# One layer: gated recurrence, causal convolution, routed experts, per-layer gated input

A Trainium2 kernel in raw Bass, and a series of changes to it. Each change is traced through the code, then its result is given.

The kernel takes 256 prompt tokens and 32 sample tokens through one layer: a gated recurrence and a 31-tap convolution, an output projection added to `X2`, a routed set of experts, and a gated per-layer input held in `ple3`. The sync queue streams weights into a ring of six slots; the tensor queue writes matmuls and transposes into the eight banks of `ps`; ScalarE and VectorE empty the banks into `arena` and other SBUF buffers. The output projection is made in two parts per bank of `X_BANK`: `out_first` sums chunks 0 to 3, and later `row_block` calls add chunks 4 to 7. Each engine runs its own queue in the order written, and only counted semaphores such as `pl_mm`, `pl_ready`, `out_mm` and `mixc_ready` order the queues against each other.

## The inputs

The reference program's inputs, by name, type and shape:

~~~text
x_prompt: float32 [1, 256, 1024]
x_sample: float32 [1, 32, 1024]
state_hgrn: float32 [1, 1, 4, 128, 128]
cache_conv: float32 [1, 1, 30, 512]
p_prompt: float32 [1, 1, 256, 256]
p_sample: float32 [1, 1, 32, 256]
norm_mix: float32 [1, 1024]
w_in: float32 [1, 1024, 3072]
hgrn_lb_logits: float32 [2, 512]
hgrn_norm: float32 [1, 512]
conv_w: float32 [1, 31, 512]
conv_b: float32 [1, 512]
conv_ln_g: float32 [1, 512]
conv_ln_b: float32 [1, 512]
w_out: float32 [1, 1024, 1024]
norm_ffn: float32 [1, 1024]
w_router: float32 [1, 1024, 32]
b_router: float32 [1, 32]
w_gate_up: float32 [1, 32, 1024, 2048]
b_gate_up: float32 [1, 32, 2048]
w_down: float32 [1, 32, 1024, 1024]
b_down: float32 [1, 32, 1024]
w_ple: float32 [1, 256, 1024]
norm_ple: float32 [1, 1024]
w_ple_gate: float32 [1, 1024, 1024]
norm_final: float32 [1024]
~~~

## The kernel

This version passes the check below. Parts that the changes do not touch are left out, as marked.

~~~python
from contextlib import ExitStack
import numpy as np
import concourse.bass as bass
from concourse import mybir
ALU = mybir.AluOpType
ACT = mybir.ActivationFunctionType
F32 = mybir.dt.float32
BF16 = mybir.dt.bfloat16
I32 = mybir.dt.int32
U32 = mybir.dt.uint32
AX = mybir.AxisListType.X
P = 128
D = 1024
DC = D // P
NB = 3
SEQ, DEC = 256, 32
T = SEQ + DEC
ROWS = [P, P, DEC]
H, KD = 4, 128
W = H * KD
CW = 31
PAD = CW - 1
UP = PAD + SEQ + PAD + DEC
CV = UP - PAD
CH = 32
NCH = T // CH
HALVES = [16, 8, 4, 2, 1]
NLEV = len(HALVES) + 1
E = 32
TOPK = 4
SLOTS = 64
PAIRS = E // 2
OVER = 4
LIST = 24
MORE = SEQ * TOPK // SLOTS + DEC * TOPK // SLOTS
RING = 6
UNIT = 4096
LEAD = 9
PER = 12
EARLY = 5
FREE = 5
SMALL = 1080
EPS = 1e-6
LIMIT, ALPHA = 7.0, 1.702
TINY = 2.0 ** -64
C_ID, C_TRI, C_ONE, C_IOTA, C_MASK, C_EYE, C_OVER = 0, 128, 256, 384, 448, 640, 674
C_END = C_OVER + OVER * PAIRS
R_MIX, R_FFN, R_PLE, R_LB, R_CB, R_LG, R_LBI, R_HN, R_END = 0, 8, 16, 24, 32, 36, 40, 44, 48
R_XG = R_END + CW * H
# ... lines 50 to 65 left out
    def __init__(self, engine, semaphore):
        self.engine, self.semaphore, self.count = engine, semaphore, 0
    def inc(self, ins):
        ins.then_inc(self.semaphore, 1)
        self.count += 1
        return self.count
    def link(self, ins):
        self.engine.wait_ge(self.semaphore, self.inc(ins))
def convolve(V, own, chunks, taps, U, out, par, done, ready):
    for w in taps:
        for cc in chunks:
# ... lines 77 to 85 left out
            else:
                V.scalar_tensor_tensor(out=out[:, cc, 0:SEQ], in0=U[:, cc, w:w + SEQ], scalar=tap,
                                       in1=out[:, cc, 0:SEQ], op0=ALU.mult, op1=ALU.add)
                ins = V.scalar_tensor_tensor(out=out[:, cc, SEQ:T], in0=U[:, cc, w + CV - DEC:w + CV],
                                             scalar=tap, in1=out[:, cc, CV - DEC:CV], op0=ALU.mult, op1=ALU.add)
            if w < CW - 1:
                done[cc] = own.inc(ins)
            else:
                ins.then_inc(ready, 1)
def program(nc, a, o):
    with ExitStack() as ctx:
        def sb(name, cols, dt=F32):
            return ctx.enter_context(nc.sbuf_tensor(name, [P, cols], dt))
        def sem(name):
            return ctx.enter_context(nc.semaphore(name))
        ps = ctx.enter_context(nc.psum_tensor("ps", [P, 8, 512], F32))
# ... lines 102 to 112 left out
        def cs(at, n, rows=P):
            return cst[0:rows, at:at + n]
        ident, tri, ones = cs(C_ID, P), cs(C_TRI, P), cs(C_ONE, P)
        used = [0]
        def sm(n):
            used[0] += n
            assert used[0] <= SMALL, used[0]
            return small[:, used[0] - n:used[0]]
        def blocks(x, b=NB):
            return x.rearrange("p (b n) -> p b n", b=b)
# ... lines 123 to 135 left out
        ARENA = 15248
        arena = sb("arena", ARENA)
        at = [0]
        def ar(n):
            at[0] += n
            assert at[0] <= ARENA, at[0]
            return arena[:, at[0] - n:at[0]]
# ... lines 143 to 146 left out
        U = blocks(U_flat, H)
# ... lines 148 to 158 left out
        A_Q = DC * T
        A_CONV = A_Q + 3 * H * T + H * UP
        A_QD = A_CONV + H * CV
        A_ST = A_QD + 2 * H * T + NB * W
# ... lines 163 to 169 left out
        v, g = blocks(ple[:, 0:NB * W]), blocks(ple[:, NB * W:2 * NB * W])
        ple3, X2 = blocks(ple[:, :]), blocks(acc[:, :])
        lq, lk = xs[:, 0:H * T], xs[:, H * T:2 * H * T]
        og = blocks(arena[:, A_Q:A_Q + NB * W])
# ... lines 174 to 183 left out
        def h4(x):
            return blocks(x, H)
        at2 = [A_CONV]
        def ex(n):
            at2[0] += n
            assert at2[0] <= ARENA, at2[0]
            return arena[:, at2[0] - n:at2[0]]
# ... lines 191 to 207 left out
        def pcol(at, n):
            return par[:, at:at + n]
        def by_token(at, n, t):
            return par[:, at:at + n].unsqueeze(2).broadcast_to([P, n, t])
        S = {n: sem(n) for n in (
# ... lines 213 to 218 left out
            "lev_neg", "lev_exp", "lev_q", "lev_k", "lev_mm", "lev_done", "kdt_mm", "kdt_ready",
            "um_mm", "st_ready", "o_mm", "osq_ready", "gated", "hvar", "hsqrt", "mixa_ready", "mixa_mm", "mixa_copied",
            "conv_ready", "mean_mm", "csq_ready", "var_mm", "cvar",
            "csqrt", "cn_ready", "csig_ready", "mixc_ready", "tail_mm", "tail_ready",
            "out_mm", "x2_ready", "pl_mm", "xn2_ready", "xt2_mm", "lg_mm", "top_ready",
            "wexp", "msk_ready", "gat_ready", "pos_mm", "table_ready", "gT_mm", "wr_ready", "x2_lo", "x2_hi", "bias_ready", "zero_ready",
            "gw_zero",
            "unit_done", "oneh_ready", "sel_cur", "sel_ready", "selg_cur", "selg_ready",
            "gath_mm", "xt_ev", "gate_ready", "sig_ready", "up_ready", "gs_ready", "hid_ready", "hidt_mm",
            "hidt_ev", "y_ev", "gw_mm", "gw_ev", "comb_mm", "comb_add",
            "rs4_ready", "x3t_mm", "h3_ready", "pg_mm", "pg_sig", "x4_ready", "y_ready0", "y_ready1", "y_ready2",
            "y_scaled", "last_rstd", "out_done")}
        S["pl_ready"] = [sem(f"pl_ready{i}") for i in range(6)]
        full = [sem(f"ring_full{i}") for i in range(RING)]
        def slot(u):
            return ring[:, (u % RING) * UNIT:(u % RING + 1) * UNIT]
        block = ctx.enter_context(nc.Block())
        outs = {n: o[i] for i, n in enumerate(("yp", "ys", "sp", "cp", "ss", "cs"))}
        GROUPS = [1, 0, 5, 4, 2, 3]
        PROJ_DONE = [4, 8, 12, 16, 19, 22]
        O_BANK = (6, 7, 0)
        T3_BANK = (6, 7, 0, 1, 2, 3)
        PG_BANK = (4, 5, 6, 7, 0, 1)
        PL_BANK = (1, 2, 5, 7, 6, 7)
        PL_ORDER = (0, 1, 3, 2, 4, 5)
        X_BANK = ((1, 2), (5, 6), (7, 0))
        ROW_OF = [(a["x_prompt"], 0), (a["x_prompt"], P), (a["x_sample"], 0)]
        @block.sync
        def _(sp):
            for b in range(NB):
                src, r = ROW_OF[b]
                sp.dma_start(X2[0:ROWS[b], b, :], src[0, r:r + ROWS[b], :]).then_inc(S[f"x_in{b}"], 16)
            sp.dma_start(cst[:, :], a["consts"]).then_inc(S["cst_in"], 16)
            at_row = 0
            rows = par_rows[:, 0:P]
            for name, n in (("norm_mix", 8), ("norm_ffn", 8), ("norm_ple", 8), ("hgrn_lb_logits", 8),
                            ("conv_b", 4), ("conv_ln_g", 4), ("conv_ln_b", 4), ("hgrn_norm", 4)):
                sp.dma_start(rows[at_row:at_row + n, :],
                             a[name].rearrange("l (c p) -> (l c) p", p=P)).then_inc(S["par_in"], 16)
                at_row += n
            sp.dma_start(gain_rows, a["norm_ffn"].rearrange("l (k n) -> (l k) n", n=2 * P)).then_inc(S["par_in"], 16)
            sp.dma_start(par_rows[0:CW * H, P:2 * P],
                         a["conv_w"].rearrange("l w (c p) -> (l w c) p", p=P)).then_inc(S["par_in"], 16)
            def w_in(u, lo, hi, done):
                sp.dma_start(slot(u).rearrange("p (c n) -> p c n", c=DC)[:, :, lo:hi],
                             a["w_in"][0, :, GROUPS[u] * W + lo:GROUPS[u] * W + hi].rearrange(
                                 "(c p) n -> p c n", p=P)).then_inc(done, 16)
            w_in(0, 0, W // 2, S["w_in_head"])
            for r in range(3):
                sp.dma_start(braw[r * E:(r + 1) * E, :], a["b_gate_up"][0]).then_inc(S["raw_in"], 16)
            w_in(0, W // 2, W, full[0])
            for u in range(1, 6):
                w_in(u, 0, W, full[u])
            for n in range(2):
                u = 6 + n
                sp.wait_ge(S["proj_mm"], PROJ_DONE[u - RING])
                sp.dma_start(slot(u).rearrange("p (c n) -> p c n", c=DC),
                             a["w_out"][0, :, n * W:(n + 1) * W].rearrange("(c p) n -> p c n", p=P)
                             ).then_inc(full[u % RING], 16)
            sp.wait_ge(S["proj_mm"], PROJ_DONE[2])
            sp.dma_start(slot(8)[:, 0:2 * D].rearrange("p (c n) -> p c n", c=2),
                         a["w_ple"][0].rearrange("(c p) n -> p c n", p=P)).then_inc(full[8 % RING], 16)
            def expert_unit(j, pair2, k):
                if k < 8:
# ... lines 283 to 285 left out
                else:
                    e, r = (k - 8) // 2, k % 2 * 4 * P
                    src = a["w_down"][0, bass.ds(pair2 + e, 1), r:r + 4 * P, :].rearrange(
                        "o (p c) n -> p (o c n)", c=4)
                sp.dma_start(slot(LEAD + k), src).then_inc(full[(LEAD + k) % RING], 16)
            before = {0: ("proj_mm", PROJ_DONE[3]), 1: ("proj_mm", PROJ_DONE[4]), 2: ("proj_mm", PROJ_DONE[5]),
                      3: ("out_mm", 6), 4: ("out_mm", 6), 5: ("pl_mm", 6)}
            for k in range(PER):
                if k in before:
# ... lines 295 to 312 left out
            sp.dma_start(slot(LEAD)[:, 0:(DC - EARLY) * W].rearrange("p (c n) -> p c n", n=W),
                         a["w_ple_gate"][0, EARLY * P:D, W:2 * W].rearrange("(c p) n -> p c n", p=P)
                         ).then_inc(full[LEAD % RING], 16)
            sp.wait_ge(S["gath_mm"], steps * 2 + 2)
            sp.dma_start(nfin, a["norm_final"].rearrange("(o n) -> o n", o=1).broadcast_to([P, D])
# ... lines 318 to 324 left out
        def _(pe):
# ... lines 326 to 353 left out
            ROUND = (0, 3, 4, 5, 6, 7)
            reader = [(S["f_sig"], n + 1) for n in range(4)] + [(S["q_ready"], n + 1) for n in range(4)] + \
                     [(S["ubsig_ready"], n + 1) for n in range(4)] + [(S["u_ready"], n + 1) for n in range(4)]
            def free_bank(t):
                if t >= 6:
                    pe.wait_ge(*reader[t - 6])
                return ROUND[t % 6]
            def columns(u, part=range(4)):
                w = slot(u).rearrange("p (c n) -> p c n", c=DC)
                for cc in part:
                    if u == 0 and cc == 0:
                        pe.wait_ge(S["w_in_head"], 16)
                    elif cc == (2 if u == 0 else 0):
                        pe.wait_ge(full[u], 16)
                    bank = free_bank(4 * u + cc)
                    for k in range(DC):
# ... lines 370 to 372 left out
            def row_block(src, w, b, bank, ks, last, w_from=0):
                for k in ks:
                    if b < 2:
                        t = mm(ps[:, bank, :], src[:, k, b * P:(b + 1) * P], w[:, k - w_from, :],
                               start=(k == 0), stop=(k == last), skip_group_check=True)
                    else:
                        for q in range(4):
                            t = mm(ps[q * DEC:(q + 1) * DEC, bank, 0:P], src[:, k, SEQ:T],
                                   w[:, k - w_from, q * P:(q + 1) * P], start=(k == 0), stop=(k == last),
                                   tile_position=(0, q * DEC), skip_group_check=True)
                return t
            def level(l):
# ... lines 385 to 411 left out
            for b in range(NB):
# ... lines 413 to 417 left out
                t.then_inc(S["kdt_mm"], 1)
            pe.wait_ge(full[4], 16)
            for b in range(NB):
                bank = free_bank(16 + b)
# ... lines 422 to 456 left out
            outputs(0)
            pe.wait_ge(full[5], 16)
            wg = slot(5).rearrange("p (c n) -> p c n", c=DC)
            for i in range(1, NCH):
# ... lines 461 to 463 left out
                    row_block(hT, wg, b, bank, range(DC), DC - 1).then_inc(S["proj_mm"], 1)
                if i + 1 < NCH:
                    update(i + 1)
                outputs(i)
            def turn_outputs(b):
                n = ROWS[b]
                pe.wait_ge(S["mixa_ready"], b + 1)
                for c in range(4):
                    t = tr(ps[:, O_BANK[b], c * n:(c + 1) * n], og[0:n, b, c * P:(c + 1) * P], cs(C_ID, n, n))
                t.then_inc(S["mixa_mm"], 1)
            turn_outputs(0)
            turn_outputs(1)
            pe.wait_ge(S["g_ready"], NB)
            for s_, lo in enumerate((PAD + SEQ - PAD, UP - PAD)):
                for cc in range(H):
                    t = tr(ps[0:PAD, 3 + s_, cc * P:(cc + 1) * P], U[:, cc, lo:lo + PAD], ident)
            t.then_inc(S["tail_mm"], 1)
            pe.wait_ge(full[0], 32)
            pe.wait_ge(full[1], 32)
            wout = [slot(6 + n).rearrange("p (c n) -> p c n", c=DC) for n in range(2)]
            def out_first(b, halves=range(2)):
                if b == 0:
                    pe.wait_ge(S["st_ready"], NCH)
                pe.wait_ge(S["mixa_copied"], b + 1)
                for n in halves:
                    row_block(mixT, wout[n], b, X_BANK[b][n], range(4), DC - 1)
            out_first(0, [0])
            pe.wait_ge(S["tail_ready"], 2)
            pe.wait_ge(S["conv_ready"], H)
            for cc in range(H):
                t = mm(ps[:, 3, 0:T], ones, cacc[:, cc, 0:T], start=(cc == 0), stop=(cc == H - 1))
            t.then_inc(S["mean_mm"], 1)
            out_first(0, [1])
            pe.wait_ge(S["csq_ready"], 1)
            for cc in range(H):
                t = mm(ps[:, 4, 0:T], ones, csq[:, cc, :], start=(cc == 0), stop=(cc == H - 1))
            t.then_inc(S["var_mm"], 1)
            turn_outputs(2)
            out_first(1)
            out_first(2)
            wple = slot(8)[:, 0:2 * D].rearrange("p (c n) -> p c n", c=2)
            pTc = pT[:, :].rearrange("p (c t) -> p c t", c=2)
            def per_layer(i):
                n, b = divmod(i, NB)
                row_block(pTc, wple[:, :, n * W:(n + 1) * W], b, PL_BANK[i], range(2), 1).then_inc(S["pl_mm"], 1)
            TB = ((3, 4), (1, 2), (5, 6))
            def turn_rows(b):
                n = ROWS[b]
                pe.wait_ge(S["x2_ready"], 2 * b + 2)
                for c in range(DC):
                    t = tr(ps[:, TB[b][c // 4], (c % 4) * n:(c % 4 + 1) * n],
                           X2[0:n, b, c * P:(c + 1) * P], cs(C_ID, n, n))
                    if c % 4 == 3:
                        t.then_inc(S["xt2_mm"], 1)
            def router(b):
                n = ROWS[b]
                pe.wait_ge(S["x2_lo"], b + 1)
                pe.wait_ge(S["x2_hi"], b + 1)
                for k in range(DC):
                    t = mm(ps[0:n, 3, b * E:(b + 1) * E], hT[:, k, b * P:b * P + n], wr[:, k * E:(k + 1) * E],
                           start=(k == 0), stop=(k == DC - 1))
                t.then_inc(S["lg_mm"], 1)
            for b in range(NB):
                for n in range(2):
                    if b == 0 and n == 0:
                        for k in range(4, DC - 1):
                            pe.wait_ge(S["mixc_ready"], k - 3)
                            row_block(mixT, wout[n], b, X_BANK[b][n], [k], DC - 1)
                        pe.wait_ge(S["mixc_ready"], H)
                    ks = range(DC - 1 if b == 0 and n == 0 else 4, DC)
                    row_block(mixT, wout[n], b, X_BANK[b][n], ks, DC - 1).then_inc(S["out_mm"], 1)
                if b:
                    turn_rows(b - 1)
            pe.wait_ge(S["wr_ready"], 1)
            router(0)
            turn_rows(2)
            router(1)
            router(2)
            pe.wait_ge(full[2], 32)
            for i in PL_ORDER[:4]:
                per_layer(i)
            pe.wait_ge(S["msk_ready"], 1)
            mm(ps[:, 0, 0:4 * E], tri, msk4, start=True, stop=False, skip_group_check=True)
            for b2 in range(NB):
                t = mm(ps[:, 0, (b2 + 1) * E:4 * E].rearrange("p (b e) -> p b e", e=E), ones,
                       msk[:, b2, :].unsqueeze(1).broadcast_to([P, NB - b2, E]),
                       start=False, stop=(b2 == NB - 1), skip_group_check=True)
            t.then_inc(S["pos_mm"], 1)
            per_layer(4)
            pe.wait_ge(S["pl_ready"][3], 1)
            per_layer(5)
            G, PP, QQ = 0, 4, 6
            def gather(j):
                pe.wait_ge(S["sel_ready"], j + 1)
                for c in range(DC):
                    lo = 256 * (c // 2) + c % 2
                    for b in range(NB):
                        t = mm(ps[:, PP + c // 4, (c % 4) * P:(c % 4 + 1) * P],
                               xn2[0:ROWS[b], b, lo:lo + 255:2], sel[0:ROWS[b], b, :],
                               start=(b == 0), stop=(b == NB - 1), skip_group_check=True)
                    if c % 4 == 3:
                        t.then_inc(S["gath_mm"], 1)
            pe.wait_ge(S["xn2_ready"], NB)
            pe.wait_ge(S["pl_ready"][2], 1)
            gather(0)
            pe.wait_ge(S["gat_ready"], 1)
            for i in (0, 1, 4, 5):
                pe.wait_ge(S["pl_ready"][i], 1)
            for b in range(NB):
                t = tr(ps[0:E, 6, b * P:b * P + ROWS[b]], gat[0:ROWS[b], b, :], cs(C_ID, ROWS[b], ROWS[b]))
            t.then_inc(S["gT_mm"], 1)
            pe.wait_ge(S["bd_in"], 16)
            pe.wait_ge(S["bias_ready"], 1)
            def combine(j, b):
                if b == 0:
                    pe.wait_ge(S["gw_ev"], j + 1)
                    pe.wait_ge(S["y_ev"], j * 2 + 2)
                for n in range(2):
                    if b:
                        pe.wait_ge(S["comb_add"], j * 5 + (n + 1))
                    mm(ps[:, QQ + n, :], gw[:, b * P:(b + 1) * P],
                       ybuf[:, n * 512:(n + 1) * 512], start=True, stop=True).then_inc(S["comb_mm"], 1)
            def combine_sample(j):
                pe.wait_ge(S["comb_add"], j * 5 + 4)
                for n in range(2):
                    for q in range(4):
                        t = mm(ps[q * DEC:(q + 1) * DEC, QQ + 1, n * P:(n + 1) * P], gw[:, SEQ:T],
                               ybuf[:, n * 512 + q * P:n * 512 + (q + 1) * P], start=True, stop=True,
                               tile_position=(0, q * DEC), skip_group_check=True)
                t.then_inc(S["comb_mm"], 1)
            def step(j):
# ... lines 595 to 603 left out
                def landed(k):
                    u = LEAD + k
                    pe.wait_ge(full[u % RING], j * (16 * PER // RING) + 16 * (u // RING + 1))
                def gate_up(k):
                    landed(k)
# ... lines 609 to 619 left out
                def turn_hidden(e):
                    pe.wait_ge(S["hid_ready"], j * 2 + e + 1)
                    for r in range(4):
                        t = tr(ps[:, QQ + e, r * P:(r + 1) * P],
                               ubuf[:, 512 * e + r:512 * e + r + 509:4], ident)
                    t.then_inc(S["hidt_mm"], 1)
# ... lines 626 to 675 left out
            for i in range(6):
# ... lines 677 to 679 left out
                else:
                    for q in range(4):
                        t = mm(ps[q * DEC:(q + 1) * DEC, i, 0:P], gw[:, SEQ:T],
                               ybuf[:, n * W + q * P:n * W + (q + 1) * P], start=True, stop=True,
                               tile_position=(0, q * DEC))
                t.then_inc(S["comb_mm"], 1)
            for b in range(NB):
# ... lines 687 to 696 left out
            for b in range(NB):
# ... lines 698 to 700 left out
                if b == 0:
                    pe.wait_ge(full[LEAD % RING], steps * (16 * PER // RING) + 16 * (LEAD // RING + 1))
                row_block(h3T, late, b, PG_BANK[2 * b + 1], range(EARLY, DC), DC - 1, EARLY
                          ).then_inc(S["pg_mm"], 1)
        @block.scalar
        def _(act):
# ... lines 707 to 714 left out
            def square(n, b, junk):
                if b or n:
                    act.wait_ge(S["sq"], NB * n + b)
                fn(junk, X2[:, b, :], ACT.Square, accum_out=ss[:, b:b + 1]).then_inc(S["sq"], 1)
            def root(n, b):
                act.wait_ge(S["nvar"], NB * n + b + 1)
                fn(rstd[:, b:b + 1], rstd[:, b:b + 1], ACT.Sqrt).then_inc(S["nsqrt"], 1)
            def gate_chunks(dst, lo, hi, col):
                act.dma_start(dst[:, lo:hi, :], a["w_ple_gate"][0, lo * P:hi * P, col:col + W].rearrange(
                    "(c p) n -> p c n", p=P)).then_inc(S["gate_in"], 16)
# ... lines 725 to 734 left out
            ROUND = (0, 3, 4, 5, 6, 7)
            def rows_out(write, bank, b, n=0):
                if b < 2:
                    return write(slice(0, P), slice(n * W, (n + 1) * W), ps[:, bank, :])
                for q in range(4):
                    ins = write(slice(0, DEC), slice(n * W + q * P, n * W + (q + 1) * P),
                                ps[q * DEC:(q + 1) * DEC, bank, 0:P])
                return ins
            for cc in range(H):
# ... lines 744 to 756 left out
            def level(l):
                act.wait_ge(S["lev_neg"], l)
                fn(lev, lev, ACT.Exp).then_inc(S["lev_exp"], 1)
            def conv_gate(cc):
                act.wait_ge(S["proj_mm"], 8 + cc + 1)
                fn(h4(ubs)[:, cc, :], ps[:, ROUND[(8 + cc) % 6], 0:T], ACT.Sigmoid).then_inc(S["ubsig_ready"], 1)
# ... lines 763 to 791 left out
                act.wait_ge(S["hvar"], b + 1)
                fn(hrs[:, b * H:(b + 1) * H], hrs[:, b * H:(b + 1) * H], ACT.Sqrt).then_inc(S["hsqrt"], 1)
            act.wait_ge(S["tail_mm"], 1)
            for s_ in range(2):
                copy(tails[:, s_ * W:(s_ + 1) * W], ps[0:PAD, 3 + s_, :]).then_inc(S["tail_ready"], 1)
            act.dma_start(wr.rearrange("p (c e) -> p c e", c=DC),
                          a["w_router"][0].rearrange("(c p) e -> p c e", p=P)).then_inc(S["wr_in"], 16)
            act.wait_ge(S["st_ready"], NCH)
            act.dma_start(outs["sp"][0, 0].rearrange("h k v -> k h v"),
                          St[0].rearrange("p (h v) -> p h v", h=H)).then_inc(S["out_done"], 16)
            act.dma_start(outs["ss"][0, 0].rearrange("h k v -> k h v"),
                          So.rearrange("p (h v) -> p h v", h=H)).then_inc(S["out_done"], 16)
            act.wait_ge(S["tail_ready"], 2)
            act.dma_start(outs["cp"][0, 0], tails[:, 0:W]).then_inc(S["out_done"], 16)
            act.dma_start(outs["cs"][0, 0], tails[:, W:2 * W]).then_inc(S["out_done"], 16)
            act.wait_ge(S["mixa_mm"], NB)
            gate_chunks(gate0, FREE, DC, 0)
            gate_chunks(gate1, 0, 3, W)
            act.wait_ge(S["cvar"], 1)
            fn(croot, croot, ACT.Sqrt).then_inc(S["csqrt"], 1)
            def per_layer(i):
                n, b = divmod(i, NB)
                act.wait_ge(S["pl_mm"], PL_ORDER.index(i) + 1)
                rows_out(lambda rows, cols, x: copy(ple3[rows, b, cols], x), PL_BANK[i], b, n
                         ).then_inc(S["pl_ready"][i], 1)
            for cc in range(H):
                act.wait_ge(S["cn_ready"], cc + 1)
                fn(csq[:, cc, :], cacc[:, cc, 0:T], ACT.Sigmoid).then_inc(S["csig_ready"], 1)
            act.wait_ge(S["mixc_ready"], H)
            gate_chunks(gate1, 3, EARLY, W)
            act.wait_ge(S["out_done"], 64)
            act.dma_start(ybuf[0:E, :], a["b_down"][0]).then_inc(S["bd_in"], 16)
            def tokens_hi(b):
                n = ROWS[b]
                act.wait_ge(S["xt2_mm"], 2 * b + 2)
                copy(hT[:, 4:8, b * P:b * P + n], ps[:, ((3, 4), (1, 2), (5, 6))[b][1], 0:4 * n].rearrange(
                    "p (c t) -> p c t", c=4)).then_inc(S["x2_hi"], 1)
            def square_of(b):
                act.wait_ge(S["x2_ready"], 2 * b + 2)
                square(1, b, junk2)
            square_of(0)
            root(1, 0)
            tokens_hi(0)
            square_of(1)
            square_of(2)
            root(1, 1)
            tokens_hi(1)
            tokens_hi(2)
            root(1, 2)
            act.wait_ge(S["gated"], NB)
            for i in PL_ORDER[:4]:
                per_layer(i)
            act.wait_ge(S["top_ready"], 1)
            for b in range(NB):
                fn(wts[:, b, :], top[:, b, 0:TOPK], ACT.Exp, bias=ntop[:, b:b + 1],
                   accum_out=wsum[:, b:b + 1]).then_inc(S["wexp"], 1)
            per_layer(4)
            per_layer(5)
            act.wait_ge(S["lg_mm"], NB)
            gate_chunks(gate0, 0, FREE, 0)
            act.wait_ge(S["gT_mm"], 1)
            act.wait_ge(S["gw_zero"], 1)
            copy(gw[0:E, :], ps[0:E, 6, 0:T]).then_inc(S["gw_ev"], 1)
            def step(j):
                for n in range(2):
                    act.wait_ge(S["gate_ready"], j * 2 + (n + 1))
                    cols = slice(n * 512, (n + 1) * 512)
                    fn(sgm[:, cols], gbuf[:, cols], ACT.Sigmoid, scale=ALPHA).then_inc(S["sig_ready"], 1)
                    act.wait_ge(S["hidt_mm"], j * 2 + (n + 1))
                    copy(hidT[:, 4 * n:4 * n + 4, :],
                         ps[:, 6 + n, :].rearrange("p (c s) -> p c s", c=4)).then_inc(S["hidt_ev"], 1)
                for e in range(2):
# ... lines 864 to 880 left out
            def gate_rows(b):
                for n in range(2):
# ... lines 883 to 886 left out
                    else:
                        for q in range(4):
                            rows = slice(q * DEC, (q + 1) * DEC)
                            ins = fn(sg[0:DEC, b, n * W + q * P:n * W + (q + 1) * P], ps[rows, bank, 0:P],
                                     ACT.Sigmoid, scale=rs4[rows, 0:1])
                    ins.then_inc(S["pg_sig"], 1)
            def square_last(b):
                act.wait_ge(S["x4_ready"], 2 * b + 2)
                square(3, b, junk3)
# ... lines 896 to 936 left out
        def _(dve):
            V = nc.vector
            own = Own(dve, S["dve"])
            link = own.link
            def zero_rest(x):
                V.memset(x[DEC:64], 0.0)
                return V.memset(x[64:P], 0.0)
            zero_rest(X2[:, 2, :]).then_inc(S["zero_ready"], 1)
            V.memset(hss, 0.0)
            V.memset(msk4[:, NB * E:4 * E], 0.0)
            def mean(n, b):
                dve.wait_ge(S["sq"], NB * n + b + 1)
                V.tensor_scalar(rstd[:, b:b + 1], ss[:, b:b + 1], 1.0 / D, EPS, ALU.mult, ALU.add
                                ).then_inc(S["nvar"], 1)
            def invert(n, b):
                dve.wait_ge(S["nsqrt"], NB * n + b + 1)
                link(V.reciprocal(rstd[:, b:b + 1], rstd[:, b:b + 1]))
# ... lines 954 to 968 left out
            def columns_with_gain(dst, b, done, ready, banks, gain):
                for n in range(2):
                    t = ROWS[b]
                    dve.wait_ge(S[done], 2 * b + n + 1)
                    V.tensor_tensor(dst[:, 4 * n:4 * n + 4, b * P:b * P + t],
                                    ps[:, banks[2 * b + n], 0:4 * t].rearrange("p (c t) -> p c t", c=4),
                                    by_token(gain + 4 * n, 4, t), ALU.mult).then_inc(S[ready], 1)
# ... lines 976 to 1011 left out
            def level_q(l):
                dve.wait_ge(S["lev_exp"], l)
                if l >= 2:
                    dve.wait_ge(S["lev_mm"], l)
                else:
                    dve.wait_ge(S["bias_ready"], 1)
                V.tensor_tensor(lq, qf, lev, ALU.mult).then_inc(S["lev_q"], 1)
            def masked(l):
# ... lines 1020 to 1023 left out
                mask = cs(C_MASK + l * CH, CH)
                for lo, n, rows in ((0, 2, P), (2, 1, DEC)):
                    dst = (score if l == 0 else stmp)[0:rows, lo:lo + n]
                    ins = V.tensor_tensor(dst, raw[0:rows, lo:lo + n],
# ... lines 1028 to 1033 left out
                V.tensor_tensor(score[:, 0:2], score[:, 0:2], stmp[:, 0:2], ALU.add)
                V.tensor_tensor(score[0:DEC, 2], score[0:DEC, 2], stmp[0:DEC, 2], ALU.add
                                ).then_inc(S["lev_done"], 1)
            exponents(1)
# ... lines 1038 to 1051 left out
            for cc in range(H):
# ... lines 1053 to 1055 left out
                V.tensor_tensor(U[:, cc, PAD:PAD + SEQ], ps[:, bank, 0:SEQ], h4(ubs)[:, cc, 0:SEQ], ALU.mult)
                V.tensor_tensor(U[:, cc, UP - DEC:UP], ps[:, bank, SEQ:T], h4(ubs)[:, cc, SEQ:T], ALU.mult
                                ).then_inc(S["u_ready"], 1)
            dve.wait_ge(S["pt_ready"], 1)
            dve.wait_ge(S["u_ready"], H)
            taps_done = {}
            def taps(lo, hi):
                convolve(V, own, range(H), range(lo, hi), U, cacc, par, taps_done, S["conv_ready"])
# ... lines 1064 to 1080 left out
            def gate(b):
# ... lines 1082 to 1085 left out
                else:
                    for q in range(4):
                        x = g[0:DEC, b, q * P:(q + 1) * P]
                        ins = V.tensor_tensor(x, ps[q * DEC:(q + 1) * DEC, bank, 0:P], x, ALU.mult)
                ins.then_inc(S["g_ready"], 1)
            def gated(b):
                n = ROWS[b]
                mine = hrs[:, b * H:(b + 1) * H]
                dve.wait_ge(S["osq_ready"], b + 1)
                V.tensor_scalar(mine, hss[:, b * H:(b + 1) * H], 1.0 / KD, EPS, ALU.mult, ALU.add
                                ).then_inc(S["hvar"], 1)
                V.tensor_tensor(og[0:n, b, :], og[0:n, b, :], g[0:n, b, :], ALU.mult).then_inc(S["gated"], 1)
            def over_root(b):
                n = ROWS[b]
                mine = hrs[:, b * H:(b + 1) * H]
                dve.wait_ge(S["hsqrt"], b + 1)
                link(V.reciprocal(mine, mine))
                dve.wait_ge(S["gated"], b + 1)
                x = og[0:n, b, :].rearrange("p (h n) -> p h n", h=H)
                V.tensor_tensor(x, x, mine[0:n].unsqueeze(2).broadcast_to([n, H, KD]), ALU.mult
                                ).then_inc(S["mixa_ready"], 1)
            def outputs_gain(b):
                n = ROWS[b]
                dve.wait_ge(S["mixa_mm"], b + 1)
                V.tensor_tensor(mixT[:, 0:4, b * P:b * P + n],
                                ps[:, O_BANK[b], 0:4 * n].rearrange("p (c t) -> p c t", c=4),
                                by_token(R_HN, H, n), ALU.mult).then_inc(S["mixa_copied"], 1)
            at_tap = 14
            taps(0, at_tap)
            for i in range(NCH - 1):
# ... lines 1116 to 1119 left out
                if i in (3, 5, 7):
                    gate(i // 2 - 1)
            gated(0)
            state(NCH - 1)
            gated(1)
            over_root(0)
            over_root(1)
            taps(at_tap, CW - 1)
            outputs_gain(0)
            outputs_gain(1)
            gated(2)
            taps(CW - 1, CW)
            over_root(2)
# ... lines 1133 to 1136 left out
            V.memset(gw[E:2 * E, :], 0.0)
            V.memset(gw[2 * E:P, :], 0.0).then_inc(S["gw_zero"], 1)
            V.memset(ybuf[E:2 * E, :], 0.0).then_inc(S["y_ev"], 1)
            V.memset(ybuf[2 * E:P, :], 0.0).then_inc(S["y_ev"], 1)
            cv = cacc[:, :, 0:T]
            dve.wait_ge(S["conv_ready"], H)
            dve.wait_ge(S["mean_mm"], 1)
            link(V.scalar_tensor_tensor(out=cv, in0=ps[:, 3, 0:T].unsqueeze(1).broadcast_to([P, H, T]),
                                        scalar=-1.0 / W, in1=cv, op0=ALU.mult, op1=ALU.add))
            dve.wait_ge(S["tail_mm"], 1)
            V.tensor_tensor(csq, cv, cv, ALU.mult).then_inc(S["csq_ready"], 1)
            outputs_gain(2)
            dve.wait_ge(S["var_mm"], 1)
            V.tensor_scalar(croot, ps[:, 4, 0:T], 1.0 / W, EPS, ALU.mult, ALU.add).then_inc(S["cvar"], 1)
            dve.wait_ge(S["csqrt"], 1)
            link(V.reciprocal(croot, croot))
            link(V.tensor_tensor(cv, cv, croot.unsqueeze(1).broadcast_to([P, H, T]), ALU.mult))
            for cc in range(H):
                V.tensor_scalar(cv[:, cc, :], cv[:, cc, :], pcol(R_LG + cc, 1), pcol(R_LBI + cc, 1),
                                ALU.mult, ALU.add).then_inc(S["cn_ready"], 1)
            for cc in range(H):
                dve.wait_ge(S["csig_ready"], cc + 1)
                V.tensor_tensor(mixT[:, 4 + cc, :], cv[:, cc, :], csq[:, cc, :], ALU.mult
                                ).then_inc(S["mixc_ready"], 1)
            def residual(b):
                for n in range(2):
                    bank = X_BANK[b][n]
                    dve.wait_ge(S["out_mm"], 2 * b + n + 1)
                    if b < 2:
                        x = X2[:, b, n * W:(n + 1) * W]
                        ins = V.tensor_tensor(x, ps[:, bank, :], x, ALU.add)
                    else:
                        for q in range(4):
                            x = X2[0:DEC, b, n * W + q * P:n * W + (q + 1) * P]
                            ins = V.tensor_tensor(x, ps[q * DEC:(q + 1) * DEC, bank, 0:P], x, ALU.add)
                    ins.then_inc(S["x2_ready"], 1)
            def normalise(b):
                invert(1, b)
                V.tensor_scalar(xn2[:, b, :], X2[:, b, :], rstd[:, b:b + 1], None, ALU.mult
                                ).then_inc(S["xn2_ready"], 1)
            def tokens_lo(b):
                n = ROWS[b]
                dve.wait_ge(S["xt2_mm"], 2 * b + 1)
                V.tensor_copy(hT[:, 0:4, b * P:b * P + n],
                              ps[:, (3, 1, 5)[b], 0:4 * n].rearrange("p (c t) -> p c t", c=4)
                              ).then_inc(S["x2_lo"], 1)
# ... lines 1183 to 1221 left out
            def per_slot(x):
                return x.rearrange("p b e -> p (b e)").unsqueeze(2).broadcast_to([P, NB * 2, SLOTS])
            def columns_of(pair2, x):
                return x[:, :, bass.ds(pair2, 2)]
            def place(out, pair2, offset):
                if offset is None:
                    return V.tensor_copy(out, columns_of(pair2, posm))
                return V.tensor_scalar(out, columns_of(pair2, posm), offset, None, ALU.subtract)
            FIRST = 0
            def select(j, pair2, offset):
                if pair2 is not FIRST:
                    dve.wait_ge(S["gath_mm"], j * 2)
                place(cur, pair2, offset).then_inc(S["sel_cur"], 1)
                dve.wait_ge(S["sel_cur"], j + 1)
                V.tensor_tensor(sel.rearrange("p b (e s) -> p (b e) s", e=2), iota_s, per_slot(cur),
                                ALU.is_equal).then_inc(S["sel_ready"], 1)
            def select_bias(j, pair2):
                V.tensor_copy(oneh[0:96, :].rearrange("p (e s) -> p e s", e=2),
                              eye[0:96, bass.ds(pair2, 2)].unsqueeze(2).broadcast_to([96, 2, SLOTS])
                              ).then_inc(S["oneh_ready"], 1)
            def weigh(j, pair2, offset):
                place(curg, pair2, offset)
                V.tensor_copy(curw, columns_of(pair2, gat)).then_inc(S["selg_cur"], 1)
                dve.wait_ge(S["selg_cur"], j * 2 + 1)
                sel = selg.rearrange("p b (e s) -> p (b e) s", e=2)
                V.tensor_tensor(sel, iota_s, per_slot(curg), ALU.is_equal).then_inc(S["selg_cur"], 1)
                dve.wait_ge(S["selg_cur"], j * 2 + 2)
                V.tensor_tensor(sel, sel, per_slot(curw), ALU.mult).then_inc(S["selg_ready"], 1)
# ... lines 1250 to 1287 left out
            V.tensor_scalar(tbl[:, 1:1 + LIST], lcode, 2.0, None, ALU.mult).then_inc(S["table_ready"], 1)
            dve.wait_ge(S["pl_mm"], 6)
            link(V.memset(xdec, 0.0))
            dve.wait_ge(S["table_ready"], 1)
# ... lines 1292 to 1294 left out
            def step(j, this, following):
# ... lines 1296 to 1299 left out
                add_outputs(j, 0)
                halves = [slice(e * 512, (e + 1) * 512) for e in range(2)]
                def clamp(e):
                    cols = halves[e]
                    V.tensor_scalar(gbuf[:, cols], ps[:, 2 * e, :], LIMIT, None, ALU.min
                                    ).then_inc(S["gate_ready"], 1)
                    V.tensor_scalar(ubuf[:, cols], ps[:, 2 * e + 1, :], LIMIT, -LIMIT, ALU.min, ALU.max
                                    ).then_inc(S["up_ready"], 1)
                def swish(n):
                    cols = halves[n]
                    dve.wait_ge(S["sig_ready"], j * 2 + (n + 1))
                    V.tensor_tensor(gbuf[:, cols], gbuf[:, cols], sgm[:, cols], ALU.mult).then_inc(S["gs_ready"], 1)
                def hidden(n):
                    cols = halves[n]
                    dve.wait_ge(S["gs_ready"], j * 2 + (n + 1))
                    dve.wait_ge(S["up_ready"], j * 2 + (n + 1))
                    V.scalar_tensor_tensor(out=ubuf[:, cols], in0=ubuf[:, cols], scalar=1.0, in1=gbuf[:, cols],
                                           op0=ALU.add, op1=ALU.mult).then_inc(S["hid_ready"], 1)
# ... lines 1318 to 1331 left out
            def add_outputs(j, b):
                for n in range(2):
                    i = 2 * b + n
                    x = X2[:, b, n * 512:(n + 1) * 512]
                    dve.wait_ge(S["comb_mm"], j * 5 + (i + 1))
                    V.tensor_tensor(x, ps[:, 6 + n, :], x, ALU.add).then_inc(S["comb_add"], 1)
            def add_sample(j):
                dve.wait_ge(S["comb_mm"], j * 5 + 5)
                V.tensor_tensor(xdec, ps[:, 7, 0:2 * P], xdec, ALU.add).then_inc(S["comb_add"], 1)
# ... lines 1341 to 1349 left out
            for i in range(6):
# ... lines 1351 to 1355 left out
                else:
                    link(V.tensor_tensor(ps[:, i, 0:P], ps[:, i, 0:P], xdec[:, n * P:(n + 1) * P], ALU.add))
                    for q in range(4):
                        y = x[:, q * P:(q + 1) * P]
                        ins = V.tensor_tensor(y, ps[q * DEC:(q + 1) * DEC, i, 0:P], y, ALU.add)
                ins.then_inc(S["comb_add"], 1)
            for b in range(NB):
# ... lines 1363 to 1366 left out
            for q in range(4):
                ins = V.tensor_copy(rs4[q * DEC:(q + 1) * DEC, :], rstd[0:DEC, 2:3])
            ins.then_inc(S["rs4_ready"], 1)
            for b in range(NB):
                rows = slice(0, ROWS[b])
                for n in range(2):
                    cols = slice(n * 512, (n + 1) * 512)
                    dve.wait_ge(S["pg_sig"], 2 * b + n + 1)
                    link(V.tensor_tensor(sg[rows, b, cols], sg[rows, b, cols], ple3[rows, b, cols], ALU.mult))
                    V.tensor_tensor(X2[rows, b, cols], X2[rows, b, cols], sg[rows, b, cols], ALU.add
                                    ).then_inc(S["x4_ready"], 1)
# ... lines 1378 to 1392 left out
            dve.wait_ge(S["y_scaled"], 3)
            V.tensor_scalar(sg[0:DEC, 2, :], sg[0:DEC, 2, :], rstd[0:DEC, 2:3], None, ALU.mult
                            ).then_inc(S["y_ready2"], 1)
INS = ["x_prompt", "x_sample", "state_hgrn", "cache_conv", "p_prompt", "p_sample", "norm_mix", "w_in",
# ... lines 1397 to 1399 left out
OUTS = [(1, SEQ, D), (1, DEC, D), (1, 1, H, KD, KD), (1, 1, PAD, W), (1, 1, H, KD, KD), (1, 1, PAD, W)]
def kernel(**inputs):
# ... lines 1402 to 1407 left out
    for name, x in given.items():
        arrays[f"in_{name}"] = x
        aps[name] = nc.dram_tensor(f"in_{name}", x.shape, mybir.dt.from_np(x.dtype), kind="ExternalInput").ap()
    for i, shape in enumerate(OUTS):
        outs.append(nc.dram_tensor(f"out_{i}", shape, F32, kind="ExternalOutput").ap())
# ... lines 1413 to 1416 left out
~~~

## The check

Each version is built for the chip and then run in the instruction-level simulator with its race detector on. The run must end, and the outputs must be finite and agree with the reference within bounds. A version can fail by a data race (a PSUM bank conflict among them), a semaphore race, a deadlock, NaN or inf, wrong values, a read of memory that it has not written, or a refusal by the build. The simulator fills memory that was never written with NaN and refuses most reads of bytes that still belong to an earlier tile.

## Change 1, to the kernel above

~~~diff
--- before.py
+++ after.py
@@ -532,6 +532,9 @@
                         pe.wait_ge(S["mixc_ready"], H)
                     ks = range(DC - 1 if b == 0 and n == 0 else 4, DC)
                     row_block(mixT, wout[n], b, X_BANK[b][n], ks, DC - 1).then_inc(S["out_mm"], 1)
+                if b == 1:
+                    for i in (2, 3):
+                        pe.wait_ge(S["pl_ready"][i], 1)
                 if b:
                     turn_rows(b - 1)
             pe.wait_ge(S["wr_ready"], 1)
@@ -539,9 +542,7 @@
             turn_rows(2)
             router(1)
             router(2)
-            pe.wait_ge(full[2], 32)
-            for i in PL_ORDER[:4]:
-                per_layer(i)
+            per_layer(4)
             pe.wait_ge(S["msk_ready"], 1)
             mm(ps[:, 0, 0:4 * E], tri, msk4, start=True, stop=False, skip_group_check=True)
             for b2 in range(NB):
~~~

The change replaces the tensor queue's loop over `PL_ORDER[:4]` and its `full[2]` wait with one `per_layer(4)`, and adds waits on `pl_ready[2]` and `pl_ready[3]` before `turn_rows(0)`. Two things are to be checked: whether `pl_ready[2]` and `pl_ready[3]` can be incremented while the tensor queue stands at the new waits, and whether each `pl_mm` count waited for stands for the `per_layer` block its waiter reads.

`pl_ready[i]` is incremented only by ScalarE's `per_layer(i)`, behind `act.wait_ge(S["pl_mm"], PL_ORDER.index(i) + 1)`: count 4 for block 2, count 3 for block 3. `pl_mm` is incremented only by the tensor queue's `per_layer`, whose first call now follows `router(2)`. The new waits stand in the `b == 1` pass, where `pl_mm` is 0. The Trainium skill's page "TensorE: Matmul & The Clock Gate" has MATMULs start in program order, so no later block passes the wait.

ScalarE's copies also lie behind `tokens_hi(0)`, which needs `xt2_mm` at 2 from `turn_rows(0)`. The circle is closed: the tensor queue waits for `pl_ready[2]`, that copy waits for `turn_rows(0)` and for `pl_mm` 4, and both lie behind the tensor queue's wait.

The counts hold a second fault. `per_layer(4)` now runs twice and `per_layer(5)` once, so `pl_mm` could not pass 3, and counts 1 to 3 would stand for blocks 4, 4 and 5 where ScalarE reads blocks 0, 1 and 3. ScalarE never gets that far, so the deadlock is met first.

Verdict: it deadlocks.

Result: the version deadlocked.

~~~text
DeadlockException: Deadlock detected!
simulate(): machine quiescent with 18 timeline(s) still parked — deadlock:
  core 0 I-1147: parked on SemWait { wait: SyncWait { sync_type: semaphore, id: 224, ant_name: Some("pl_ready2"), wait_mode: sem_ge_imm, wait_value: Some(1), wait_reg: None }, receive_overhead_ns: 12 }
  core 0 I-2052: parked on SemWait { wait: SyncWait { sync_type: semaphore, id: 175, ant_name: Some("xt2_mm"), wait_mode: sem_ge_imm, wait_value: Some(2), wait_reg: None }, receive_overhead_ns: 8 }
  core 0 I-2054: parked on DeviceAcquire { device: Engine { engine: Activation, component: WAIT_STAGE }, role: OTHER, parts: DeviceParts { mask: 65535, mode: 0 } }
[cut]
~~~

## Change 2, to the kernel above

~~~diff
--- before.py
+++ after.py
@@ -239,8 +239,7 @@
         O_BANK = (6, 7, 0)
         T3_BANK = (6, 7, 0, 1, 2, 3)
         PG_BANK = (4, 5, 6, 7, 0, 1)
-        PL_BANK = (1, 2, 5, 7, 6, 7)
-        PL_ORDER = (0, 1, 3, 2, 4, 5)
+        PL_BANK = (3, 4, 3, 4, 7, 6)
         X_BANK = ((1, 2), (5, 6), (7, 0))
         ROW_OF = [(a["x_prompt"], 0), (a["x_prompt"], P), (a["x_sample"], 0)]
         @block.sync
@@ -481,31 +480,36 @@
             pe.wait_ge(full[0], 32)
             pe.wait_ge(full[1], 32)
             wout = [slot(6 + n).rearrange("p (c n) -> p c n", c=DC) for n in range(2)]
-            def out_first(b, halves=range(2)):
+            def out_first(b):
                 if b == 0:
                     pe.wait_ge(S["st_ready"], NCH)
                 pe.wait_ge(S["mixa_copied"], b + 1)
-                for n in halves:
+                for n in range(2):
                     row_block(mixT, wout[n], b, X_BANK[b][n], range(4), DC - 1)
-            out_first(0, [0])
+            out_first(0)
             pe.wait_ge(S["tail_ready"], 2)
             pe.wait_ge(S["conv_ready"], H)
             for cc in range(H):
                 t = mm(ps[:, 3, 0:T], ones, cacc[:, cc, 0:T], start=(cc == 0), stop=(cc == H - 1))
             t.then_inc(S["mean_mm"], 1)
-            out_first(0, [1])
+            turn_outputs(2)
+            out_first(1)
             pe.wait_ge(S["csq_ready"], 1)
             for cc in range(H):
                 t = mm(ps[:, 4, 0:T], ones, csq[:, cc, :], start=(cc == 0), stop=(cc == H - 1))
             t.then_inc(S["var_mm"], 1)
-            turn_outputs(2)
-            out_first(1)
             out_first(2)
+            pe.wait_ge(full[2], 32)
+            pe.wait_ge(S["cvar"], 1)
             wple = slot(8)[:, 0:2 * D].rearrange("p (c n) -> p c n", c=2)
             pTc = pT[:, :].rearrange("p (c t) -> p c t", c=2)
             def per_layer(i):
                 n, b = divmod(i, NB)
                 row_block(pTc, wple[:, :, n * W:(n + 1) * W], b, PL_BANK[i], range(2), 1).then_inc(S["pl_mm"], 1)
+            for i in range(4):
+                if i >= 2:
+                    pe.wait_ge(S["pl_ready"][i - 2], 1)
+                per_layer(i)
             TB = ((3, 4), (1, 2), (5, 6))
             def turn_rows(b):
                 n = ROWS[b]
@@ -532,6 +536,9 @@
                         pe.wait_ge(S["mixc_ready"], H)
                     ks = range(DC - 1 if b == 0 and n == 0 else 4, DC)
                     row_block(mixT, wout[n], b, X_BANK[b][n], ks, DC - 1).then_inc(S["out_mm"], 1)
+                if b == 1:
+                    for i in (2, 3):
+                        pe.wait_ge(S["pl_ready"][i], 1)
                 if b:
                     turn_rows(b - 1)
             pe.wait_ge(S["wr_ready"], 1)
@@ -539,9 +546,7 @@
             turn_rows(2)
             router(1)
             router(2)
-            pe.wait_ge(full[2], 32)
-            for i in PL_ORDER[:4]:
-                per_layer(i)
+            per_layer(4)
             pe.wait_ge(S["msk_ready"], 1)
             mm(ps[:, 0, 0:4 * E], tri, msk4, start=True, stop=False, skip_group_check=True)
             for b2 in range(NB):
@@ -549,8 +554,6 @@
                        msk[:, b2, :].unsqueeze(1).broadcast_to([P, NB - b2, E]),
                        start=False, stop=(b2 == NB - 1), skip_group_check=True)
             t.then_inc(S["pos_mm"], 1)
-            per_layer(4)
-            pe.wait_ge(S["pl_ready"][3], 1)
             per_layer(5)
             G, PP, QQ = 0, 4, 6
             def gather(j):
@@ -564,11 +567,10 @@
                     if c % 4 == 3:
                         t.then_inc(S["gath_mm"], 1)
             pe.wait_ge(S["xn2_ready"], NB)
-            pe.wait_ge(S["pl_ready"][2], 1)
             gather(0)
             pe.wait_ge(S["gat_ready"], 1)
-            for i in (0, 1, 4, 5):
-                pe.wait_ge(S["pl_ready"][i], 1)
+            pe.wait_ge(S["pl_ready"][4], 1)
+            pe.wait_ge(S["pl_ready"][5], 1)
             for b in range(NB):
                 t = tr(ps[0:E, 6, b * P:b * P + ROWS[b]], gat[0:ROWS[b], b, :], cs(C_ID, ROWS[b], ROWS[b]))
             t.then_inc(S["gT_mm"], 1)
@@ -809,11 +811,14 @@
             gate_chunks(gate1, 0, 3, W)
             act.wait_ge(S["cvar"], 1)
             fn(croot, croot, ACT.Sqrt).then_inc(S["csqrt"], 1)
+            act.wait_ge(S["gated"], NB)
             def per_layer(i):
                 n, b = divmod(i, NB)
-                act.wait_ge(S["pl_mm"], PL_ORDER.index(i) + 1)
+                act.wait_ge(S["pl_mm"], i + 1)
                 rows_out(lambda rows, cols, x: copy(ple3[rows, b, cols], x), PL_BANK[i], b, n
                          ).then_inc(S["pl_ready"][i], 1)
+            per_layer(0)
+            per_layer(1)
             for cc in range(H):
                 act.wait_ge(S["cn_ready"], cc + 1)
                 fn(csq[:, cc, :], cacc[:, cc, 0:T], ACT.Sigmoid).then_inc(S["csig_ready"], 1)
@@ -838,9 +843,6 @@
             tokens_hi(1)
             tokens_hi(2)
             root(1, 2)
-            act.wait_ge(S["gated"], NB)
-            for i in PL_ORDER[:4]:
-                per_layer(i)
             act.wait_ge(S["top_ready"], 1)
             for b in range(NB):
                 fn(wts[:, b, :], top[:, b, 0:TOPK], ACT.Exp, bias=ntop[:, b:b + 1],
@@ -1154,6 +1156,13 @@
             for cc in range(H):
                 V.tensor_scalar(cv[:, cc, :], cv[:, cc, :], pcol(R_LG + cc, 1), pcol(R_LBI + cc, 1),
                                 ALU.mult, ALU.add).then_inc(S["cn_ready"], 1)
+            dve.wait_ge(S["gated"], NB)
+            dve.wait_ge(S["pl_mm"], 3)
+            for q in range(4):
+                ins = V.tensor_copy(ple3[0:DEC, 2, q * P:(q + 1) * P], ps[q * DEC:(q + 1) * DEC, 3, 0:P])
+            ins.then_inc(S["pl_ready"][2], 1)
+            dve.wait_ge(S["pl_mm"], 4)
+            V.tensor_copy(ple3[:, 0, W:2 * W], ps[:, 4, :]).then_inc(S["pl_ready"][3], 1)
             for cc in range(H):
                 dve.wait_ge(S["csig_ready"], cc + 1)
                 V.tensor_tensor(mixT[:, 4 + cc, :], cv[:, cc, :], csq[:, cc, :], ALU.mult
~~~

The change moves `per_layer` blocks 0 to 3 ahead of the second half of the output projection, through banks 3 and 4, and divides their copies into `ple3` between ScalarE and VectorE. Two things are to be checked: whether every earlier reader of banks 3 and 4 has finished before each `per_layer` write, and whether the waits on `pl_mm`, `pl_ready`, `cvar` and `gated` form no cycle across the three queues.

Before these sums, banks 3 and 4 hold the tails, whose copies raise `tail_ready` to 2 before the mean sum. VectorE reads the mean in bank 3 under `link`, then raises `csq_ready`; its read of the variance in bank 4 raises `cvar`. The tensor queue waits for both before `per_layer(0)`. Blocks 2 and 3 follow `pl_ready[0]` and `pl_ready[1]`; `turn_rows(0)` follows `pl_ready[2]` and `pl_ready[3]`. `X_BANK` names neither bank, so no open sum is touched. Blocks 4 and 5, in banks 7 and 6, come after `turn_rows(2)` has waited for `x2_ready` at 6 and `router(2)` for `x2_hi` at 3, so `residual(2)` and `tokens_hi(2)` have read those banks. MATMULs complete in program order (the Trainium skill, "TensorE: Matmul & The Clock Gate"), so `pl_mm` at `i + 1` means block `i`.

`turn_outputs(2)` needs only `over_root(2)`, which VectorE issues before its `mean_mm` wait. `ple3` shares its columns with `g`, and both copying engines wait for `gated` at 3, the guard that the kernel already used. `gated` at 3 and `cvar` precede every `pl_mm` wait on VectorE. ScalarE raises `csqrt`, then takes `pl_mm` 1 and 2; its copies release blocks 2 and 3.

VectorE passes `csqrt`, raises `cn_ready` to 4, and copies at `pl_mm` 3 and 4 before its first `csig_ready` wait. ScalarE's sigmoids need only `cn_ready`, so `mixc_ready` rises and the tensor queue proceeds. No wait depends on work behind itself.

Verdict: it passes the check.

Result: the version passed the check.

## Change 3, on top of change 2

~~~diff
--- before.py
+++ after.py
@@ -239,7 +239,8 @@
         O_BANK = (6, 7, 0)
         T3_BANK = (6, 7, 0, 1, 2, 3)
         PG_BANK = (4, 5, 6, 7, 0, 1)
-        PL_BANK = (3, 4, 3, 4, 7, 6)
+        PL_BANK = (1, 2, 5, 7, 6, 7)
+        PL_ORDER = (0, 1, 3, 2, 4, 5)
         X_BANK = ((1, 2), (5, 6), (7, 0))
         ROW_OF = [(a["x_prompt"], 0), (a["x_prompt"], P), (a["x_sample"], 0)]
         @block.sync
~~~

The change restores the earlier `PL_BANK` table and the `PL_ORDER` tuple, and leaves the order of the `per_layer` calls and the VectorE copies as they are. Two things are to be checked: whether banks 3 and 4, named in the VectorE copies into `ple3`, are those that `per_layer(2)` and `per_layer(3)` write, and whether no `PL_BANK` entry used early holds an unfinished `out_first` sum.

`PL_BANK[2]` is now 5 and `PL_BANK[3]` is 7, so blocks 2 and 3 land there. VectorE still reads `ps[q * DEC:(q + 1) * DEC, 3, 0:P]` and `ps[:, 4, :]`, where the latest matmuls are the mean sum and the variance sum over columns `0:T`. `pl_mm` reaches 3 and 4, so the copies run and put convolution statistics into `ple3`.

`X_BANK` is `((1, 2), (5, 6), (7, 0))`. The `out_first` calls leave sums over chunks 0 to 3 in those six banks, and the later `row_block` calls go on from chunk 4 without a start flag. In between, `per_layer` 0 to 3 write banks 1, 2, 5 and 7 with `start=(k == 0)`. The Trainium skill's page "PSUM — Partial Sum Buffer" says such a matmul overwrites its output and clears the written-bits of the whole bank on the quadrants it touches, here all four.

Four of six sums therefore lose chunks 0 to 3, and `residual` adds them to `X2`. Every semaphore count is still met, so the run ends with wrong `yp` and `ys`; the state and tail outputs do not pass through `X2`.

Verdict: it gives wrong values.

Result: the version gave wrong values.

~~~text
output 0 (1, 256, 1024): relative error 1.043e+00 (under 2e-2 is asked for); farthest at (0, 90, 577): 3.3422181606292725 for -3.6628334522247314
output 1 (1, 32, 1024): relative error 1.268e+00 (under 2e-2 is asked for); farthest at (0, 3, 252): 8.612285614013672 for -1.572020411491394
output 2 (1, 1, 4, 128, 128): relative error 3.710e-06 (under 2e-2 is asked for); farthest at (0, 0, 2, 62, 114): 1.3698803186416626 for 1.3698915243148804
output 3 (1, 1, 30, 512): relative error 2.316e-06 (under 2e-2 is asked for); farthest at (0, 0, 16, 378): 3.7278151512145996 for 3.7278454303741455
output 4 (1, 1, 4, 128, 128): relative error 4.763e-06 (under 2e-2 is asked for); farthest at (0, 0, 0, 107, 19): -1.5158082246780396 for -1.5158238410949707
[cut]
~~~
